# Two-layer adaptive-norm transformer with latent attention and a mixture of experts

A Trainium2 kernel in raw Bass, and a series of changes to it. Each change is traced through the code, then its result is given.

The kernel runs two transformer layers over 256 tokens on explicitly programmed engines, each layer with attention and 64 routed experts beside a shared one. SP streams weight chunks through a ring of five slots; PE waits on one `chunk_in` semaphore per slot and gives slots back through `chunk_used`, which ACT and DVE also read as a progress count. Adaptive-norm parameters come from `ada_step`: PE writes partial rows into `bank[7]`, ACT copies them to `ada_row`, and `ada_columns` sums them into columns that DVE adds to biases in `mod`. Expert weights alternate between two buffers per pair of experts, and PE, ACT and DVE pass each pair along by semaphores counted by pair number.

## The inputs

The reference program's inputs, by name, type and shape:

~~~text
x: float32 [1, 256, 1024]
c: float32 [1, 1024]
pos: int32 [1, 256]
ada_w: float32 [2, 1024, 6144]
ada_b: float32 [2, 6144]
norm1_g: float32 [2, 1024]
norm2_g: float32 [2, 1024]
a_w_qkv: float32 [1, 1024, 3072]
a_q_norm: float32 [1, 64]
a_k_norm: float32 [1, 64]
a_w_o: float32 [1, 1024, 1024]
kv_ada_w: float32 [1024, 2048]
kv_ada_b: float32 [2048]
kv_norm_g: float32 [1024]
kv_w_down: float32 [1024, 288]
kv_latent_norm: float32 [256]
kv_w_uk: float32 [256, 1024]
kv_w_uv: float32 [256, 1024]
kv_k_norm: float32 [96]
b_w_dq: float32 [1, 1024, 384]
b_q_latent_norm: float32 [1, 384]
b_w_uq: float32 [1, 384, 1536]
b_q_norm: float32 [1, 96]
b_w_o: float32 [1, 1024, 1024]
moe_w_router: float32 [2, 1024, 64]
moe_router_bias: float32 [2, 64]
moe_w_gate_up: float32 [2, 64, 1024, 512]
moe_w_down: float32 [2, 64, 256, 1024]
moe_shared_gate_up: float32 [2, 1024, 512]
moe_shared_down: float32 [2, 256, 1024]
~~~

## The kernel

This version passes the check below. Parts that the changes do not touch are left out, as marked.

~~~python
from contextlib import ExitStack
import numpy as np
import concourse.bass as bass
from concourse import mybir
P = 128
F32 = mybir.dt.float32
F32R = mybir.dt.float32r
I32 = mybir.dt.int32
ALU = mybir.AluOpType
ACT = mybir.ActivationFunctionType
AX_X = mybir.AxisListType.X
N = 256
NT = N // P
D = 1024
KT = D // P
H = 16
HD = 64
QR = 384
KVR = 256
ROPE = 32
QK = HD + ROPE
QW = 4 * QK
E = 64
G = 8
TOPG = 4
TOPK = 6
FE = 256
ROUTED_SCALE = 2.5
THETA = 10000.0
EPS = 1e-6
C = 64
FIRST_ADA = 8
OVER = 24
ITEMS = E + OVER
ADA_COL = 256
MASKED = -1e30
PI = float(np.float32(3.1415925))
RING = 5
CH = 2048
SC = 3 * P
CO, _at = {}, 0
for _name, _n in (("ident", P), ("tri", P), ("ones", P), ("logcount", SC), ("causal", SC), ("slot1", C),
                  ("iota", OVER), ("inv", ROPE // 2), ("halves", 2), ("row", 1), ("eps", 1), ("halfpi", 1)):
    CO[_name] = (_at, _at + _n)
    _at += _n
NCONST = _at
VR, _at = {}, 0
for _name, _n in (("ada_b", 96), ("norm1_g", 16), ("norm2_g", 16), ("kv_ada_b", 16), ("kv_norm_g", 8),
                  ("c", 8), ("b_q_latent_norm", 3), ("kv_latent_norm", 2), ("a_q_norm", 1),
                  ("a_k_norm", 1), ("b_q_norm", 1), ("kv_k_norm", 1)):
    VR[_name] = (_at, _at + _n)
    _at += _n
NROWS = _at
NROWS_B = NROWS - P
def constants():
    c = np.zeros((P, NCONST), np.float32)
    q = np.arange(P)[:, None]
    k = np.arange(P)[None, :]
    def put(name, value):
        c[:, CO[name][0]:CO[name][1]] = value
    put("ident", q == k)
    put("tri", q < k)
    put("ones", 1.0)
    dist = np.concatenate([q - k, q + P - k, q - k], axis=1)
    seen = (dist <= 128).astype(np.int64) + (dist % 4 == 0) + (dist % 16 == 0)
    put("logcount", np.where((dist >= 0) & (seen > 0), np.log(np.maximum(seen, 1)), MASKED))
    put("causal", np.where(dist >= 0, 0.0, MASKED))
    put("slot1", np.arange(1, C + 1)[None, :])
    put("iota", np.arange(OVER)[None, :])
    put("inv", np.power(np.float32(THETA), -np.arange(ROPE // 2, dtype=np.float32) / (ROPE // 2))[None, :])
    put("row", q)
    put("halves", (q // 64) == np.arange(2)[None, :])
    put("eps", EPS)
    put("halfpi", np.pi / 2)
    return c
def build(nc: bass.Bass, t: dict, out: bass.AP):
    with ExitStack() as ctx:
        sems = {}
        def sem(name):
            if name not in sems:
                sems[name] = ctx.enter_context(nc.semaphore(name))
            return sems[name]
        def sb(name, shape, dt=F32, scope=ctx):
            return scope.enter_context(nc.sbuf_tensor(name, shape, dt))
        bank = [ctx.enter_context(nc.psum_tensor(f"bank{i}", [P, 512], F32)) for i in range(8)]
# ... lines 86 to 96 left out
        bias_row = sb("bias_row", [P, 2, E])
        ropeg = sb("ropeg", [P, 2, ROPE])
        pos_q = sb("pos_q", [P, NT], I32)
        pos_qf = sb("pos_qf", [P, NT])
# ... lines 101 to 106 left out
        eps_c = cst[:, CO["eps"][0]:CO["eps"][1]]
        def const(name, rows=P):
            return cst[0:rows, CO[name][0]:CO[name][1]]
        def col(name, i=0, n=1, rows=P):
            return vcol[0:rows, VR[name][0] + i:VR[name][0] + i + n]
# ... lines 112 to 142 left out
                def in_kT(*shape):
                    n = int(np.prod(shape))
                    v = flat_kT[:, at[0]:at[0] + n]
                    at[0] += n
                    names = "abcd"[:len(shape)]
                    return v.rearrange(f"p ({' '.join(names)}) -> p {' '.join(names)}", **dict(zip(names, shape)))
# ... lines 149 to 155 left out
            def hs_row(r):
                return hs_rs[:, r, :, :].rearrange("p t h -> p (t h)")
            hkvT = qT[:, 0:8, :]
        with ExitStack() as moe:
# ... lines 160 to 192 left out
            w_gu_1 = [sb(f"w_gu_1{u}", [P, KT, 2 * FE], scope=moe) for u in range(2)]
        w_gu, w_dn = [w_gu_0, w_gu_1], [w_dn_0, w_dn_1]
        junk = sb("junk", [P, D])
        def rows_loads():
            loads = []
            for name in ("ada_b", "norm1_g", "norm2_g", "kv_ada_b", "kv_norm_g", "c", "b_q_latent_norm", "kv_latent_norm"):
                r0, r1 = VR[name]
                src = t[name]
                if len(src.shape) == 2:
                    src = src.rearrange("l (k p) -> (l k) p", p=P)
                else:
                    src = src.rearrange("(k p) -> k p", p=P)
                tile, off = (rows_a, 0) if r0 < P else (rows_b, P)
                loads.append((tile[r0 - off:r1 - off, :], src))
            for name, n, reps in (("a_q_norm", HD, 2), ("a_k_norm", HD, 2), ("b_q_norm", QK, 1), ("kv_k_norm", QK, 1)):
                src = t[name] if len(t[name].shape) == 2 else t[name].rearrange("(a n) -> a n", a=1)
                r = VR[name][0] - P
                for rep in range(reps):
                    loads.append((rows_b[r:r + 1, rep * n:rep * n + n], src))
            return loads
        ROWS_IN = 16 * len(rows_loads())
        chunks = []
        def chunk(name, src, k, n):
            chunks.append((name, src, k, n))
        def by_rows(w):
            return w.rearrange("(k p) n -> p k n", p=P)
        def ada_chunk(n):
            src, j = (t["ada_w"][n // 24], n % 24) if n < 48 else (t["kv_ada_w"], n - 48)
            chunk(("ada", n), by_rows(src)[:, :, j * 256:(j + 1) * 256], KT, 256)
        ada_by_qkv = [FIRST_ADA + 2 * c for c in range(12)]
        at_head = FIRST_ADA + 24
        ada_by_pair = [[at_head + 3 * g, at_head + 3 * g + 2] if g % 2 == 0 else [at_head + 3 * g + 1] for g in range(H // 2)]
        for n in range(FIRST_ADA):
            ada_chunk(n)
        for j in range(12):
            chunk(("qkv", 0, j), by_rows(t["a_w_qkv"][0])[:, :, j * 256:(j + 1) * 256], KT, 256)
            for n in (0, 1):
                ada_chunk(ada_by_qkv[j] + n)
        for g in range(H // 2):
            for n in ada_by_pair[g]:
                ada_chunk(n)
                ada_chunk(n + 1)
        for l in range(2):
            if l == 1:
                kvd = by_rows(t["kv_w_down"])
                chunk(("kvd", 1, 0), kvd[:, :, 0:KVR], KT, KVR)
                chunk(("kvd", 1, 1), kvd[:, :, KVR:KVR + ROPE], KT, ROPE)
                dq = by_rows(t["b_w_dq"][0])
                chunk(("dq", 1, 0), dq[:, :, 0:256], KT, 256)
                chunk(("dq", 1, 1), dq[:, :, 256:QR], KT, QR - 256)
                chunk(("uk", 1, 0), by_rows(t["kv_w_uk"]), 2, D)
                for j in range(4):
                    chunk(("uq", 1, j), by_rows(t["b_w_uq"][0])[:, :, j * QW:(j + 1) * QW], 3, QW)
                chunk(("uv", 1, 0), by_rows(t["kv_w_uv"]), 2, D)
            wo = by_rows(t["a_w_o"][0] if l == 0 else t["b_w_o"][0])
            for j in range(4):
                chunk(("wo", l, j), wo[:, :, j * 256:(j + 1) * 256], KT, 256)
# ... lines 250 to 254 left out
        def slot(name):
            i = number[name]
            _, _, k, n = chunks[i]
            return ring[:, i % RING, 0:k * n].rearrange("p (k n) -> p k n", k=k)
        def link(eng, ins):
            s = sem("chain_" + eng[0])
            eng[1] += 1
            ins.then_inc(s, 1)
            eng[2].wait_ge(s, eng[1])
        block = ctx.enter_context(nc.Block())
        @block.sync
        def _(sp):
            def load_chunks(names):
                for name in names:
                    i = number[name]
                    _, src, k, n = chunks[i]
                    if i >= RING:
                        sp.wait_ge(sem("chunk_used"), i - RING + 1)
                    sp.dma_start(slot(name), src).then_inc(sem(f"chunk_in{i % RING}"), 16)
            def pair_loads(l, i, which, e0, e1, last_user):
                for half in range(2):
                    if last_user is not None:
                        sp.wait_ge(sem(f"gu_done{l}"), 2 * last_user + 1 + half)
                    for u, e in ((0, e0), (1, e1)):
                        ks = slice(half * KT // 2, (half + 1) * KT // 2)
                        sp.dma_start(w_gu[which][u][:, ks, :], gu_src[l](e)[:, ks, :]).then_inc(sem(f"gu_in{l}{which}{half}"), 16)
                if which == 1 and last_user is None:
                    sp.wait_ge(sem("chunk_used"), number[("sgu", l, 1)] + 1)
                for u, e in ((0, e0), (1, e1)):
                    if last_user is not None:
                        sp.wait_ge(sem(f"down_done{l}"), 2 * last_user + 1 + u)
                    sp.dma_start(w_dn[which][u][:, :, :], dn_src[l](e)).then_inc(sem(f"dn_in{l}{which}{u}"), 16)
            gu_all = t["moe_w_gate_up"].rearrange("l e (k p) n -> l p e k n", p=P)
            dn_all = t["moe_w_down"].rearrange("l e (k p) n -> l p e k n", p=P)
            gu_src = [lambda e, l=l: gu_all[l][:, bass.ds(e, 1), :, :].rearrange("p e k n -> p (e k) n") for l in range(2)]
            dn_src = [lambda e, l=l: dn_all[l][:, bass.ds(e, 1), :, :].rearrange("p e k n -> p (e k) n") for l in range(2)]
            order = [c[0] for c in chunks]
            cut = [number[("sdn", 0, 0)] + 1, len(order)]
            done = 0
            for l in range(2):
                before_wo = number[("wo", l, 0)]
                if l == 0:
                    load_chunks(order[0:before_wo])
                    done = before_wo
                else:
                    sp.wait_ge(sem("x_new"), 2)
                pair_loads(l, 0, 0, 0, 1, None)
                load_chunks(order[done:cut[l]])
                done = cut[l]
                if l == 0:
                    ahead = order[done:done + RING]
                sp.wait_ge(sem("x_new"), 2 * l + 1)
                pair_loads(l, 1, 1, 2, 3, None)
                with sp.Fori(1, E // 4) as d:
                    pair_loads(l, 2 * d, 0, 4 * d, 4 * d + 1, 2 * d - 2)
                    pair_loads(l, 2 * d + 1, 1, 4 * d + 2, 4 * d + 3, 2 * d - 1)
                sp.wait_ge(sem("table"), l + 1)
                trips = sp.value_load(tab_i[0:1, OVER:OVER + 1], min_val=E // 2, max_val=ITEMS // 2)
                def overflow(i, n, last_user):
                    e0 = sp.value_load(tab_i[0:1, bass.ds(n, 1)], min_val=0, max_val=E - 1)
                    e1 = sp.value_load(tab_i[0:1, bass.ds(n + 1, 1)], min_val=0, max_val=E - 1)
                    pair_loads(l, i, 0, e0, e1, last_user)
# ... lines 317 to 321 left out
                if l == 0:
                    load_chunks(ahead)
                    done += RING
            sp.wait_ge(sem("x_new"), 4)
            sp.dma_start(out.rearrange("b (t p) d -> p (b t) d", p=P), x[:, :, :]).then_inc(sem("stored"), 16)
            sp.wait_ge(sem("stored"), 16)
        @block.tensor
        def _(pe):
            def use(name):
                i = number[name]
                pe.wait_ge(sem(f"chunk_in{i % RING}"), 16 * (i // RING + 1))
                return slot(name)
            def used(ins):
                ins.then_inc(sem("chunk_used"), 1)
            def mm(o, a, b, first, last):
                return nc.tensor.matmul(o, a, b, start=first, stop=last)
            def tr(o, a, rows=P):
                return nc.tensor.transpose(o, a, const("ident")[0:rows, 0:rows])
            def norm_transposes(n):
                pe.wait_ge(sem("xn_ready"), 2 * n + 2)
                for j in range(4):
                    for kk in range(2):
                        for ti in range(NT):
                            k = 2 * j + kk
                            last = tr(bank[j][:, kk * N + ti * P:kk * N + (ti + 1) * P], xn[:, ti, k * P:(k + 1) * P])
                    last.then_inc(sem("xT_ps"), 1)
                pe.wait_ge(sem("hT_dve"), 2 * (n + 1))
                pe.wait_ge(sem("hT_act"), 2 * (n + 1))
            ada_next = [0]
            def ada_columns():
                n = ada_next[0]
                pe.wait_ge(sem("row_sb"), n // 2)
                for m in range(2):
                    c = ADA_COL + 2 * (n - 2) + m
                    last = mm(bank[7][:, c:c + 3:2], ada_row[:, m * P:(m + 1) * P], const("halves"), True, True)
                return last
            def ada_step():
                if ada_next[0]:
                    ada_columns()
                n = ada_next[0]
                both = [use(("ada", n)), use(("ada", n + 1))]
                for k in range(0, KT, 2):
                    for piece in range(2):
                        for odd in range(2):
                            r = 64 * piece + 32 * odd
                            last = mm(bank[7][r:r + 1, 0:256], csilu[:, k + odd:k + odd + 1], both[piece][:, k + odd, :],
                                      k == 0, k == KT - 2)
                        if k == KT - 2:
                            used(last)
                ada_next[0] += 2
            def gates(l):
                for g in range(2):
                    pe.wait_ge(sem("diag"), 2 * l + g + 1)
                    for half in range(2):
                        b = bank[half]
                        mm(b[:, :], const("ones"), diag[:, 4 * half:4 * half + 4, :].rearrange("p k n -> p (k n)"), True, True)\
                            .then_inc(sem("gate_ps"), 1)
                    pe.wait_ge(sem("gate_sb"), 2 * (2 * l + g) + 2)
            def attention(l, q_of, k_of):
                heads, pairs = H * l, H // 2 * l
                def scores(g):
                    if g >= 2:
                        pe.wait_ge(sem("s_ready"), heads + 2 * g - 2)
                    for c0, c1, kn in ((0, P, P), (P, SC, N)):
                        for h in (2 * g, 2 * g + 1):
                            last = mm(bank[h % 4][:, c0:c1], q_of(h)[:, c0:c0 + P], k_of(h)[:, 0:kn], True, True)
                    last.then_inc(sem("s_ps"), 1)
                def p_transposes(h):
                    pe.wait_ge(sem("p_norm"), heads + h + 1)
                    if h >= 2:
                        pe.wait_ge(sem("pT_sb"), heads + h - 1)
                    for c in range(3):
                        last = tr(bank[4 + h % 2][:, c * P:(c + 1) * P], p_sb[:, h % 4, c * P:(c + 1) * P])
                    last.then_inc(sem("pT_ps"), 1)
                def values(g):
                    pe.wait_ge(sem("pT_sb"), heads + 2 * g + 2)
                    if g >= 1:
                        pe.wait_ge(sem("o_sb"), pairs + g)
                    for q, c, ti in ((0, 0, 0), (1, 1, 0), (1, 2, 1)):
                        for u, h in enumerate((2 * g, 2 * g + 1)):
                            last = mm(bank[6][u * HD:(u + 1) * HD, q * P:(q + 1) * P], v_sb[:, ti, h * HD:(h + 1) * HD],
                                      pT_sb[:, h % 4, c * P:(c + 1) * P], c < 2, c != 1)
                    last.then_inc(sem("o_ps"), 1)
# ... lines 405 to 426 left out
            def experts(l):
# ... lines 428 to 437 left out
                def shared_gate_up(j):
                    w = use(("sgu", l, j))
                    for f in range(2):
                        for k in range(KT):
                            last = mm(bank[6 + j][:, f * N:(f + 1) * N], w[:, k, f * P:(f + 1) * P], hT[:, k, :],
                                      k == 0, k == KT - 1)
                    used(last)
# ... lines 445 to 448 left out
                mm(bank[4][:, E:2 * E], const("ones"), chosen[:, 0, :], True, False)
                mm(bank[4][:, E:2 * E], const("tri"), chosen[:, 1, :], False, True).then_inc(sem("ranks"), 1)
                for ti in range(NT):
                    last = mm(bank[5][0:E, 0:1], chosen[:, ti, :], const("ones")[:, 0:1], ti == 0, ti == NT - 1)
# ... lines 453 to 457 left out
                mm(bank[5][0:E, 6:7], const("ones")[0:E, 0:E], flag[:, 0:1], False, True)
                mm(bank[5][0:1, 8:9], flag[:, 3:4], const("ones")[0:E, 0:1], True, True).then_inc(sem("places"), 1)
                pe.wait_ge(sem("slots"), l + 1)
                pe.wait_ge(sem("sh_g"), l + 1)
# ... lines 462 to 469 left out
                for ti in range(NT):
                    o = bank[7][:, ti * OVER:(ti + 1) * OVER]
                    for c in range(3):
                        mm(o, rtT[:, 0, ti * P:(ti + 1) * P], onehot[:, c, :], c == 0, False)
                    mm(o, const("ones")[0:E, :], onehot[:, 3, :], False, True)
                for ti in range(NT):
                    mm(bank[7][:, 64 + ti * OVER:64 + (ti + 1) * OVER], rtT[:, 1, ti * P:(ti + 1) * P], onehot[:, 4, :],
                       True, True)
                mm(bank[7][0:1, 128:128 + OVER], const("row")[0:E, :], onehot[:, 4, :], True, True)\
                    .then_inc(sem("over_ps"), 1)
                w = use(("sdn", l, 0))
                pe.wait_ge(sem("h_act"), 2 * l + 2)
                pe.wait_ge(sem("h_dve"), 2 * l + 2)
                for ti in range(NT):
                    for half in range(2):
                        for f in range(2):
                            last = nc.tensor.matmul(bank[2 * ti + half][:, :], sh_h[:, f, ti * P:(ti + 1) * P],
                                                    w[:, f, half * 512:(half + 1) * 512], start=f == 0, stop=False,
                                                    skip_group_check=True)
                used(last)
                pe.wait_ge(sem("table"), l + 1)
                def gate_up(p, which, turn):
                    pe.wait_ge(sem(f"xg_ready{l}"), p + 1)
                    pe.wait_ge(sem(f"st_ready{l}"), p + 1)
                    for half in range(2):
                        pe.wait_ge(sem(f"gu_in{l}{which}{half}"), 32 * turn)
                        for k in range(half * KT // 2, (half + 1) * KT // 2):
                            for u in range(2):
                                last = mm(bank[5][u * C:(u + 1) * C, :], xg[:, k, u * C:(u + 1) * C], w_gu[which][u][:, k, :],
                                          k == 0, k == KT - 1)
                        last.then_inc(sem(f"gu_done{l}"), 1)
                def scatter(count, stop):
                    pe.wait_ge(sem(f"y_act{l}"), 2 * count)
                    pe.wait_ge(sem(f"y_dve{l}"), count)
                    for ti in range(NT):
                        for half in range(2):
                            for y in (y_hi, y_lo):
                                last = nc.tensor.matmul(bank[2 * ti + half][:, :], st[:, ti * P:(ti + 1) * P],
                                                        y[:, half * 512:(half + 1) * 512], start=False,
                                                        stop=stop and y is y_lo, skip_group_check=True)
                    return last
                def gather(count):
                    pe.wait_ge(sem(f"sel_ready{l}"), count)
                    for k in range(KT):
                        b = bank[4 if k < 4 else 7]
                        for ti in range(NT):
                            last = mm(b[:, (k % 4) * P:(k % 4 + 1) * P], h_tok[:, ti, k * P:(k + 1) * P],
                                      sel[:, ti, :, :].rearrange("p u c -> p (u c)"), ti == 0, ti == NT - 1)
                    last.then_inc(sem(f"gath_done{l}"), 1)
                def middle(p):
                    pe.wait_ge(sem(f"hh_ready{l}"), p + 1)
                    for f in range(2):
                        last = tr(bank[6][:, f * P:(f + 1) * P], hh[:, f * P:(f + 1) * P])
                    last.then_inc(sem(f"hhT_done{l}"), 1)
                def weights_transposed(p):
                    pe.wait_ge(sem(f"selw_ready{l}"), p + 1)
                    for ti in range(NT):
                        last = tr(bank[5][:, ti * P:(ti + 1) * P], selw[:, ti, :, :].rearrange("p u c -> p (u c)"))
                    last.then_inc(sem(f"stT_done{l}"), 1)
                def down(p, which, turn):
                    pe.wait_ge(sem(f"hhT_sb{l}"), p + 1)
                    for u in range(2):
                        pe.wait_ge(sem(f"dn_in{l}{which}{u}"), 16 * turn)
                    for half in range(2):
                        if half == 1:
                            pe.wait_ge(sem(f"xg_ready{l}"), p + 2)
                        for f in range(2):
                            for u in range(2):
                                ins = mm(bank[6 + half][u * C:(u + 1) * C, :], hhT[:, f, u * C:(u + 1) * C],
                                         w_dn[which][u][:, f, half * 512:(half + 1) * 512], f == 0, f == 1)
                                if half == 1 and f == 1:
                                    ins.then_inc(sem(f"down_done{l}"), 1)
                gather(1)
                trips = pe.value_load(tab_i[0:1, OVER:OVER + 1], min_val=E // 2, max_val=ITEMS // 2)
                def pair(p, which, turn):
                    gate_up(p, which, turn)
                    scatter(p + 1, False)
                    middle(p)
                    gather(p + 2)
                    weights_transposed(p)
                    down(p, which, turn)
                with pe.Fori(0, E // 4) as d:
                    pair(2 * d, 0, d + 1)
                    pair(2 * d + 1, 1, d + 1)
                with pe.If(trips > E // 2):
                    with pe.Fori(E // 2, trips) as p:
                        pair(p, 0, p - E // 2 + E // 4 + 1)
                scatter(trips + 1, True).then_inc(sem("routed"), 1)
            pe.wait_ge(sem("rows_in"), ROWS_IN)
            pe.wait_ge(sem("const_in"), 16)
            tr(bank[7][:, 0:P], rows_a[:, :])
            nc.tensor.transpose(bank[7][:, P:NROWS], rows_b[0:NROWS_B, :], const("ident")[0:NROWS_B, 0:NROWS_B])\
                .then_inc(sem("vcol_ps"), 1)
            pe.wait_ge(sem("csilu"), 1)
            for n in range(FIRST_ADA // 2):
                ada_step()
            ada_columns().then_inc(sem("ada_ps"), 1)
            norm_transposes(0)
            def qk_transposes(c):
                pe.wait_ge(sem("qkv_sb"), c + 1)
                if c >= 2:
                    pe.wait_ge(sem("qkT_sb"), c - 1)
                for b2 in range(2):
                    for ti in range(NT):
                        last = tr(bank[4 + c % 2][:, b2 * N + ti * P:b2 * N + (ti + 1) * P],
                                  qkn[:, c % 3, ti * N + b2 * P:ti * N + (b2 + 1) * P])
                last.then_inc(sem("qkT_ps"), 1)
            for c in range(12):
                w = use(("qkv", 0, c))
                if c >= 4:
                    pe.wait_ge(sem("qkv_sb"), c - 3)
                for ti in range(NT):
                    for k in range(KT):
                        last = mm(bank[c % 4][:, ti * N:(ti + 1) * N], hT[:, k, ti * P:(ti + 1) * P], w[:, k, :],
                                  k == 0, k == KT - 1)
                used(last)
                ada_step()
                if 2 <= c < 10:
                    qk_transposes(c - 2)
            pe.wait_ge(sem("qkv_sb"), 12)
            pe.wait_ge(sem("qkT_sb"), 8)
            pair = lambda tt: (lambda h: tt[HD * (h % 2):HD * (h % 2) + HD, h // 2, :])
            attention(0, pair(qT), pair(kT))
            norm_transposes(1)
            experts(0)
            norm_transposes(2)
            for i, (name, b, n) in enumerate(((("kvd", 1, 0), 4, KVR), (("kvd", 1, 1), 5, ROPE), (("dq", 1, 0), 6, 256),
                                              (("dq", 1, 1), 7, QR - 256))):
                w = use(name)
                src = hkvT if name[0] == "kvd" else hT
                for ti in range(NT):
                    for k in range(KT):
                        last = mm(bank[b][:, ti * n:(ti + 1) * n], src[:, k, ti * P:(ti + 1) * P], w[:, k, :],
                                  k == 0, k == KT - 1)
                used(last)
            pe.wait_ge(sem("lat_n"), 1)
            for kk in range(2):
# ... lines 607 to 609 left out
            def up(name, src, kn, n, banks):
                w = use(name)
                for ti in range(NT):
                    for half, b in enumerate(banks[ti]):
                        for k in range(kn):
                            last = mm(bank[b][:, 0:n], src[:, k, ti * P:(ti + 1) * P], w[:, k, half * n:(half + 1) * n],
                                      k == 0, k == kn - 1)
                used(last)
# ... lines 618 to 638 left out
            for g in range(8):
                pe.wait_ge(sem("qk_norm"), g // 2 + 2)
                for side, (src, b) in enumerate(((q_sb, 0), (k_sb, 2))):
                    if g >= 2:
                        pe.wait_ge(sem("mT_act" if side == 0 else "mT_dve"), g - 1)
                    for hh_ in range(2):
                        for ti in range(NT):
# ... lines 646 to 656 left out
        def _(act):
            A = ["act", 0, act]
            def after(name):
                act.wait_ge(sem("chunk_used"), number[name] + 1)
            def copy(o, i, **kw):
                return nc.scalar.activation(o, i, ACT.Copy, **kw)
# ... lines 663 to 669 left out
            for l in range(2):
                act.dma_start(bias_row[:, l, :], t["moe_router_bias"][l:l + 1, :].broadcast_to([P, E])).then_inc(sem("small_in"), 16)
            act.dma_start(ropeg[:, 0, :], t["b_q_norm"][0:1, HD:QK].broadcast_to([P, ROPE])).then_inc(sem("small_in"), 16)
            act.dma_start(ropeg[:, 1, :], t["kv_k_norm"].rearrange("(a n) -> a n", a=1)[:, HD:QK].broadcast_to([P, ROPE]))\
               .then_inc(sem("small_in"), 16)
            act.dma_start(pos_k[:, :], t["pos"].broadcast_to([P, N])).then_inc(sem("small_in"), 16)
            act.dma_start(pos_q[:, :], t["pos"].rearrange("b (t p) -> p (b t)", p=P), allow_slow_non_contiguous=True).then_inc(sem("small_in"), 16)
            act.wait_ge(sem("vcol"), 1)
            nc.scalar.activation(csilu[:, :], col("c", 0, 8), ACT.Silu).then_inc(sem("csilu"), 1)
            def ada_rows(n):
                after(("ada", n + 1))
                copy(ada_row[:, :], bank[7][:, 0:256]).then_inc(sem("row_sb"), 1)
            def gates(l):
                for g in range(2):
                    if l == 1 and g == 0:
                        act.wait_ge(sem("x_new"), 2)
                    for half in range(2):
                        act.wait_ge(sem("gate_ps"), 2 * (2 * l + g) + half + 1)
                        copy(gate[:, g, half * 512:(half + 1) * 512], bank[half][:, :]).then_inc(sem("gate_sb"), 1)
            def norm(n, outs):
                if n == 0:
                    act.wait_ge(sem("x_in"), 16)
                else:
                    act.wait_ge(sem("x_new"), n)
                for ti in range(NT):
                    link(A, nc.scalar.activation(junk[:, :], x[:, ti, :], ACT.Square, accum_out=small[:, ti:ti + 1]))
                nc.scalar.activation(small[:, 2:4], small[:, 0:2], ACT.Sqrt, bias=eps_c, scale=1.0 / D)\
                    .then_inc(sem("x_rt"), 1)
                act.wait_ge(sem("amp"), 1 if n == 0 else 2)
                for j in (1, 3):
                    act.wait_ge(sem("xT_ps"), 4 * n + j + 1)
                    for a, s0, dst in outs:
                        for kk in range(2):
                            k = 2 * j + kk
                            last = nc.scalar.activation(dst[:, k, :], bank[j][:, kk * N:(kk + 1) * N], ACT.Identity,
                                                        bias=mod[:, s0 + k:s0 + k + 1], scale=amp[:, a, k:k + 1])
                    last.then_inc(sem("hT_act"), 1)
# ... lines 707 to 731 left out
            def experts(l):
# ... lines 733 to 735 left out
                for j in (0, 2):
                    act.wait_ge(sem("h_ps"), 4 * l + j + 1)
                    copy(h_tok[:, j // 2, 0:512], bank[j][:, :]).then_inc(sem("h_act"), 1)
                after(("sgu", l, 0))
                nc.scalar.activation(sh_g[:, :, :].rearrange("p f n -> p (f n)"), bank[6][:, :], ACT.Silu)\
                    .then_inc(sem("sh_g"), 1)
                def gathered(count):
                    act.wait_ge(sem(f"gath_done{l}"), count)
                    for b, k in ((7, 4), (4, 0)):
                        last = copy(xg[:, k:k + 4, :].rearrange("p k c -> p (k c)"), bank[b][:, :])
                    last.then_inc(sem(f"xg_ready{l}"), 1)
                act.wait_ge(sem("table"), l + 1)
                gathered(1)
                trips = act.value_load(tab_i[0:1, OVER:OVER + 1], min_val=E // 2, max_val=ITEMS // 2)
                with act.Fori(0, trips) as p:
                    act.wait_ge(sem(f"gu_done{l}"), 2 * p + 2)
                    nc.scalar.activation(sg[:, :], bank[5][:, 0:FE], ACT.Silu).then_inc(sem(f"silu_done{l}"), 1)
                    gathered(p + 2)
                    act.wait_ge(sem(f"st_ready{l}"), p + 2)
                    act.wait_ge(sem(f"down_done{l}"), 2 * p + 2)
                    for half in range(2):
                        copy(y_hi[:, half * 512:(half + 1) * 512], bank[6 + half][:, :], scale=w_slot[:, :])\
                            .then_inc(sem(f"y_act{l}"), 1)
            for n in range(0, FIRST_ADA, 2):
                ada_rows(n)
            norm(0, ((0, 0, hT),))
            for c in range(12):
                if c < 8:
                    after(("qkv", 0, c))
                    if c >= 2:
                        act.wait_ge(sem("ssq"), c - 1)
                    nc.scalar.activation(sq[:, c % 2, :], bank[c % 4][:, :], ACT.Square).then_inc(sem("sq"), 1)
                ada_rows(ada_by_qkv[c])
                if c < 8:
                    act.wait_ge(sem("ssq"), c + 1)
                    nc.scalar.activation(srt[:, c, :], ssq[:, c, :], ACT.Sqrt, bias=eps_c, scale=1.0 / HD)\
                        .then_inc(sem("srt"), 1)
                if 2 <= c < 10:
                    b = c - 2
                    act.wait_ge(sem("qkT_ps"), b + 1)
                    src = bank[4 + b % 2][:, :]
                    if b < 4:
                        copy(qT[:, 2 * b:2 * b + 2, :].rearrange("p k n -> p (k n)"), src, scale=qk_gain[:, 0:1])\
                            .then_inc(sem("qkT_sb"), 1)
                    else:
                        copy(kT[:, 2 * b - 8:2 * b - 6, :].rearrange("p k n -> p (k n)"), src).then_inc(sem("qkT_sb"), 1)
            attention(0)
# ... lines 783 to 790 left out
            for ti in range(NT):
                nc.scalar.activation(junk[:, 512 + ti * ROPE:512 + (ti + 1) * ROPE], kpe[:, ti, :], ACT.Square, accum_out=small[:, 12 + ti:13 + ti])
                link(A, nc.scalar.activation(junk[:, 0:KVR], lat_kv[:, ti, :], ACT.Square, accum_out=small[:, 8 + ti:9 + ti]))
            nc.scalar.activation(small[:, 14:16], small[:, 8:10], ACT.Sqrt, bias=eps_c, scale=1.0 / KVR)\
# ... lines 795 to 818 left out
            def qk_root(n):
                act.wait_ge(sem("qk_ss"), n + 1)
                r = slice(0, 32) if n == 0 else slice(8 * n - 8, 8 * n)
                nc.scalar.activation(hs_row(3 if n == 0 else 2)[:, r], hs_row(1 if n == 0 else 0)[:, r], ACT.Sqrt, bias=eps_c,
                                     scale=1.0 / QK).then_inc(sem("qk_rt"), 1)
# ... lines 824 to 845 left out
        def _(dve):
            V = ["dve", 0, dve]
            v = nc.vector
            def after(name):
                dve.wait_ge(sem("chunk_used"), number[name] + 1)
            def flat(a):
                return a.rearrange("p a b -> p (a b)")
# ... lines 853 to 863 left out
            def modulation(biases, amps):
                for (b0, bn, bias) in biases:
                    last = v.tensor_tensor(mod[:, b0:b0 + bn], bank[7][:, ADA_COL + b0:ADA_COL + b0 + bn], bias, ALU.add)
                link(V, last)
                for a, s0, g in amps:
                    last = v.scalar_tensor_tensor(out=amp[:, a, :], in0=mod[:, s0:s0 + 8], scalar=1.0, in1=g, op0=ALU.add,
                                                  op1=ALU.mult)
                last.then_inc(sem("amp"), 1)
# ... lines 872 to 874 left out
            def gate_diagonal(l, g):
                s0 = 48 * l + (16 if g == 0 else 40)
                if 2 * l + g:
                    dve.wait_ge(sem("gate_ps"), 2 * (2 * l + g))
                v.tensor_tensor(diag[:, :, :], const("ident").unsqueeze(1).broadcast_to([P, KT, P]),
                                mod[:, s0:s0 + 8].unsqueeze(2).broadcast_to([P, KT, P]), ALU.mult)\
                    .then_inc(sem("diag"), 1)
            def norm(n, outs):
                dve.wait_ge(sem("x_rt"), n + 1)
                link(V, v.reciprocal(small[:, 4:6], small[:, 2:4]))
                for ti in range(NT):
                    v.tensor_scalar(xn[:, ti, :], x[:, ti, :], small[:, 4 + ti:5 + ti], None, ALU.mult)\
                        .then_inc(sem("xn_ready"), 1)
                for j in (0, 2):
                    dve.wait_ge(sem("xT_ps"), 4 * n + j + 1)
                    for a, s0, dst in outs:
                        for kk in range(2):
                            k = 2 * j + kk
                            last = v.tensor_scalar(dst[:, k, :], bank[j][:, kk * N:(kk + 1) * N], amp[:, a, k:k + 1],
                                                   mod[:, s0 + k:s0 + k + 1], ALU.mult, ALU.add)
                    last.then_inc(sem("hT_dve"), 1)
# ... lines 896 to 945 left out
            def experts(l):
# ... lines 947 to 999 left out
                def of_pair(table, p):
                    return table[:, :, bass.ds(2 * p, 2)].unsqueeze(3).broadcast_to([P, NT, 2, C])
                def select(p):
                    v.tensor_tensor(sel[:, :, :, :], slot1, of_pair(slot_of, p), ALU.is_equal)\
                        .then_inc(sem(f"sel_ready{l}"), 1)
# ... lines 1005 to 1033 left out
                with dve.Fori(0, trips) as p:
# ... lines 1035 to 1045 left out
                    v.tensor_reduce(w_slot[:, :], bank[5][:, 0:N], AX_X, ALU.add)
                    v.tensor_scalar(st[:, :], bank[5][:, 0:N], 0.0, None, ALU.is_gt).then_inc(sem(f"st_ready{l}"), 1)
                    dve.wait_ge(sem(f"st_ready{l}"), p + 2)
                    for half in range(2):
# ... lines 1050 to 1093 left out
            link(V, v.scalar_tensor_tensor(out=a3, in0=a2, scalar=-1.0, in1=a2, op0=ALU.mult, op1=ALU.max))
            v.tensor_scalar(a3, a3, -1.0, float(np.pi / 2), ALU.mult, ALU.add).then_inc(sem("angles"), 1)
            norm(2, ((2, 48, hT), (4, 96, hkvT)))
            after(("kvd", 1, 0))
            link(V, v.tensor_copy(flat(lat_kv[:, :, :]), bank[4][:, :]))
            after(("kvd", 1, 1))
            v.tensor_copy(flat(kpe[:, :, :]), bank[5][:, 0:NT * ROPE]).then_inc(sem("lat_raw"), 1)
            after(("dq", 1, 1))
            link(V, v.tensor_copy(lat_q[:, :, 0:256], bank[6][:, :].rearrange("p (t n) -> p t n", t=NT)))
# ... lines 1103 to 1113 left out
            def rotate(a, b, s, c, shape):
                names = "abc"[:len(shape) - 1]
                sizes = dict(zip(names, shape[1:]))
                r = [rt[:, n, 0:int(np.prod(shape[1:]))].rearrange(f"p ({' '.join(names)}) -> p {' '.join(names)}", **sizes)
                     for n in range(4)]
                for n, (m, f) in enumerate(((a, c), (b, s), (a, s), (b, c))):
                    last = v.tensor_tensor(r[n], m, f, ALU.mult)
                link(V, last)
                v.tensor_tensor(a, r[0], r[1], ALU.subtract)
                link(V, v.tensor_tensor(b, r[2], r[3], ALU.add))
# ... lines 1124 to 1134 left out
            def q_norm(j):
                dve.wait_ge(sem("qk_rt"), j + 2)
                r = slice(8 * j, 8 * j + 8)
                link(V, v.reciprocal(hs_row(4)[:, r], hs_row(2)[:, r]))
                qj = q_sb[:, :, 4 * j:4 * j + 4, :]
                v.tensor_tensor(qj, qj, hs_row(4)[:, r].rearrange("p (t h) -> p t h", t=NT).unsqueeze(3)
                                .broadcast_to([P, NT, 4, QK]), ALU.mult).then_inc(sem("qk_norm"), 1)
            def k_norm():
                dve.wait_ge(sem("qk_rt"), 1)
                link(V, v.reciprocal(hs_row(5), hs_row(3)))
                for ti in range(NT):
                    kn = k_sb[:, ti, :, 0:HD]
                    v.tensor_tensor(kn, kn, hs_rs[:, 5, ti, :].unsqueeze(2).broadcast_to([P, H, HD]), ALU.mult)
                    last = v.tensor_tensor(k_sb[:, ti, :, HD:QK], kpe[:, ti:ti + 1, :].broadcast_to([P, H, ROPE]),
                                           hs_rs[:, 5, ti, :].unsqueeze(2).broadcast_to([P, H, ROPE]), ALU.mult)
                last.then_inc(sem("qk_norm"), 1)
# ... lines 1151 to 1177 left out
        def _(pool):
            nc.gpsimd.memset(rows_b[:, :], 0.0).then_inc(sem("rows_zero"), 1)
_INS = ["x", "c", "pos", "ada_w", "ada_b", "norm1_g", "norm2_g", "a_w_qkv", "a_q_norm", "a_k_norm", "a_w_o", "kv_ada_w",
# ... lines 1181 to 1183 left out
def kernel(**inputs):
# ... lines 1185 to 1188 left out
    for name in _INS + ["consts"]:
        a = np.ascontiguousarray(constants() if name == "consts" else inputs[name])
        arrays[f"in_{name}"] = a
        tensors[name] = nc.dram_tensor(f"in_{name}", a.shape, mybir.dt.from_np(a.dtype), kind="ExternalInput").ap()
    out = nc.dram_tensor("out", (1, N, D), F32, kind="ExternalOutput").ap()
# ... lines 1194 to 1197 left out
~~~

## The check

Each version is built for the chip and then run in the instruction-level simulator with its race detector on. The run must end, and the outputs must be finite and agree with the reference within bounds. A version can fail by a data race (a PSUM bank conflict among them), a semaphore race, a deadlock, NaN or inf, wrong values, a read of memory that it has not written, or a refusal by the build. The simulator fills memory that was never written with NaN and refuses most reads of bytes that still belong to an earlier tile.

## Change 1, to the kernel above

~~~diff
--- before.py
+++ after.py
@@ -40,7 +40,7 @@
 SC = 3 * P
 CO, _at = {}, 0
 for _name, _n in (("ident", P), ("tri", P), ("ones", P), ("logcount", SC), ("causal", SC), ("slot1", C),
-                  ("iota", OVER), ("inv", ROPE // 2), ("halves", 2), ("row", 1), ("eps", 1), ("halfpi", 1)):
+                  ("iota", OVER), ("inv", ROPE // 2), ("row", 1), ("eps", 1), ("halfpi", 1)):
     CO[_name] = (_at, _at + _n)
     _at += _n
 NCONST = _at
@@ -69,7 +69,6 @@
     put("iota", np.arange(OVER)[None, :])
     put("inv", np.power(np.float32(THETA), -np.arange(ROPE // 2, dtype=np.float32) / (ROPE // 2))[None, :])
     put("row", q)
-    put("halves", (q // 64) == np.arange(2)[None, :])
     put("eps", EPS)
     put("halfpi", np.pi / 2)
     return c
@@ -219,19 +218,18 @@
         def ada_chunk(n):
             src, j = (t["ada_w"][n // 24], n % 24) if n < 48 else (t["kv_ada_w"], n - 48)
             chunk(("ada", n), by_rows(src)[:, :, j * 256:(j + 1) * 256], KT, 256)
-        ada_by_qkv = [FIRST_ADA + 2 * c for c in range(12)]
+        ada_by_qkv = [[FIRST_ADA + 2 * c, FIRST_ADA + 2 * c + 1] for c in range(12)]
         at_head = FIRST_ADA + 24
-        ada_by_pair = [[at_head + 3 * g, at_head + 3 * g + 2] if g % 2 == 0 else [at_head + 3 * g + 1] for g in range(H // 2)]
+        ada_by_pair = [[at_head + 3 * g + m for m in range(3)] for g in range(H // 2)]
         for n in range(FIRST_ADA):
             ada_chunk(n)
         for j in range(12):
             chunk(("qkv", 0, j), by_rows(t["a_w_qkv"][0])[:, :, j * 256:(j + 1) * 256], KT, 256)
-            for n in (0, 1):
-                ada_chunk(ada_by_qkv[j] + n)
+            for n in ada_by_qkv[j]:
+                ada_chunk(n)
         for g in range(H // 2):
             for n in ada_by_pair[g]:
                 ada_chunk(n)
-                ada_chunk(n + 1)
         for l in range(2):
             if l == 1:
                 kvd = by_rows(t["kv_w_down"])
@@ -350,25 +348,20 @@
             ada_next = [0]
             def ada_columns():
                 n = ada_next[0]
-                pe.wait_ge(sem("row_sb"), n // 2)
+                pe.wait_ge(sem("row_sb"), n)
                 for m in range(2):
-                    c = ADA_COL + 2 * (n - 2) + m
-                    last = mm(bank[7][:, c:c + 3:2], ada_row[:, m * P:(m + 1) * P], const("halves"), True, True)
+                    c = ADA_COL + 2 * (n - 1) + m
+                    last = mm(bank[7][:, c:c + 1], ada_row[:, m * P:(m + 1) * P], const("ones")[:, 0:1], True, True)
                 return last
             def ada_step():
                 if ada_next[0]:
                     ada_columns()
-                n = ada_next[0]
-                both = [use(("ada", n)), use(("ada", n + 1))]
-                for k in range(0, KT, 2):
-                    for piece in range(2):
-                        for odd in range(2):
-                            r = 64 * piece + 32 * odd
-                            last = mm(bank[7][r:r + 1, 0:256], csilu[:, k + odd:k + odd + 1], both[piece][:, k + odd, :],
-                                      k == 0, k == KT - 2)
-                        if k == KT - 2:
-                            used(last)
-                ada_next[0] += 2
+                w = use(("ada", ada_next[0]))
+                for k in range(KT):
+                    r = 32 * (k % 4)
+                    last = mm(bank[7][r:r + 1, 0:256], csilu[:, k:k + 1], w[:, k, :], k < 4, k >= 4)
+                used(last)
+                ada_next[0] += 1
             def gates(l):
                 for g in range(2):
                     pe.wait_ge(sem("diag"), 2 * l + g + 1)
@@ -583,7 +576,8 @@
                         last = mm(bank[c % 4][:, ti * N:(ti + 1) * N], hT[:, k, ti * P:(ti + 1) * P], w[:, k, :],
                                   k == 0, k == KT - 1)
                 used(last)
-                ada_step()
+                for _ in ada_by_qkv[c]:
+                    ada_step()
                 if 2 <= c < 10:
                     qk_transposes(c - 2)
             pe.wait_ge(sem("qkv_sb"), 12)
@@ -677,7 +671,7 @@
             act.wait_ge(sem("vcol"), 1)
             nc.scalar.activation(csilu[:, :], col("c", 0, 8), ACT.Silu).then_inc(sem("csilu"), 1)
             def ada_rows(n):
-                after(("ada", n + 1))
+                after(("ada", n))
                 copy(ada_row[:, :], bank[7][:, 0:256]).then_inc(sem("row_sb"), 1)
             def gates(l):
                 for g in range(2):
@@ -756,7 +750,7 @@
                     for half in range(2):
                         copy(y_hi[:, half * 512:(half + 1) * 512], bank[6 + half][:, :], scale=w_slot[:, :])\
                             .then_inc(sem(f"y_act{l}"), 1)
-            for n in range(0, FIRST_ADA, 2):
+            for n in range(FIRST_ADA):
                 ada_rows(n)
             norm(0, ((0, 0, hT),))
             for c in range(12):
@@ -765,11 +759,12 @@
                     if c >= 2:
                         act.wait_ge(sem("ssq"), c - 1)
                     nc.scalar.activation(sq[:, c % 2, :], bank[c % 4][:, :], ACT.Square).then_inc(sem("sq"), 1)
-                ada_rows(ada_by_qkv[c])
+                ada_rows(ada_by_qkv[c][0])
                 if c < 8:
                     act.wait_ge(sem("ssq"), c + 1)
                     nc.scalar.activation(srt[:, c, :], ssq[:, c, :], ACT.Sqrt, bias=eps_c, scale=1.0 / HD)\
                         .then_inc(sem("srt"), 1)
+                ada_rows(ada_by_qkv[c][1])
                 if 2 <= c < 10:
                     b = c - 2
                     act.wait_ge(sem("qkT_ps"), b + 1)
~~~

The change handles the ada chunks one per `ada_step` instead of two, sums each chunk's rows with the `ones` column in place of `halves`, and re-cuts the chunk and `ada_rows` schedules to match. Two things are to be checked: whether PE's `ada_step` calls before `norm_transposes(0)` use every chunk ACT's first `ada_rows` loop awaits, and whether all rows of `ada_row` summed by `ones` belong to one chunk.

`FIRST_ADA` is 8, so `for n in range(FIRST_ADA // 2):` runs four steps that now take one chunk each: chunks 0 to 3. `ada_columns().then_inc(sem("ada_ps"), 1)` follows with n = 4 and fills columns 262 and 263 of `bank[7]`; the calls inside the steps filled 256 to 261, and the opening transposes cover only 0 to 168. `norm(0, ((0, 0, hT),))` takes its shift from `mod` columns 0 to 7 and `gate_diagonal` its first gate from 16, so the scale is columns 8 to 15. `modulation` reads those from `bank[7]` columns 264 to 271, which belong to chunks 4 to 7 and which nothing has written.

The rows hold: one `w` feeds rows 0, 32, 64 and 96, so `ones` sums a single chunk.

There is also a circle. ACT stands at `ada_rows(4)` for `chunk_used` 5, while PE in `norm_transposes(0)` needs `xn_ready`, which follows ACT's later `norm(0)`. The read is met first: `ada_ps` is raised before PE enters that wait, and DVE can still move.

Verdict: it reads memory that it has not written, or goes out of bounds.

Result: the version read memory that it had not written, or went out of bounds.

~~~text
RuntimeError: Attempt to read data for psum tensor bank7 (id: 8) accessed memory that's partially uninitialized
~~~

## Change 2, to the kernel above

~~~diff
--- before.py
+++ after.py
@@ -40,7 +40,7 @@
 SC = 3 * P
 CO, _at = {}, 0
 for _name, _n in (("ident", P), ("tri", P), ("ones", P), ("logcount", SC), ("causal", SC), ("slot1", C),
-                  ("iota", OVER), ("inv", ROPE // 2), ("halves", 2), ("row", 1), ("eps", 1), ("halfpi", 1)):
+                  ("iota", OVER), ("inv", ROPE // 2), ("row", 1), ("eps", 1), ("halfpi", 1)):
     CO[_name] = (_at, _at + _n)
     _at += _n
 NCONST = _at
@@ -69,7 +69,6 @@
     put("iota", np.arange(OVER)[None, :])
     put("inv", np.power(np.float32(THETA), -np.arange(ROPE // 2, dtype=np.float32) / (ROPE // 2))[None, :])
     put("row", q)
-    put("halves", (q // 64) == np.arange(2)[None, :])
     put("eps", EPS)
     put("halfpi", np.pi / 2)
     return c
@@ -219,19 +218,18 @@
         def ada_chunk(n):
             src, j = (t["ada_w"][n // 24], n % 24) if n < 48 else (t["kv_ada_w"], n - 48)
             chunk(("ada", n), by_rows(src)[:, :, j * 256:(j + 1) * 256], KT, 256)
-        ada_by_qkv = [FIRST_ADA + 2 * c for c in range(12)]
+        ada_by_qkv = [[FIRST_ADA + 2 * c, FIRST_ADA + 2 * c + 1] for c in range(12)]
         at_head = FIRST_ADA + 24
-        ada_by_pair = [[at_head + 3 * g, at_head + 3 * g + 2] if g % 2 == 0 else [at_head + 3 * g + 1] for g in range(H // 2)]
+        ada_by_pair = [[at_head + 3 * g + m for m in range(3)] for g in range(H // 2)]
         for n in range(FIRST_ADA):
             ada_chunk(n)
         for j in range(12):
             chunk(("qkv", 0, j), by_rows(t["a_w_qkv"][0])[:, :, j * 256:(j + 1) * 256], KT, 256)
-            for n in (0, 1):
-                ada_chunk(ada_by_qkv[j] + n)
+            for n in ada_by_qkv[j]:
+                ada_chunk(n)
         for g in range(H // 2):
             for n in ada_by_pair[g]:
                 ada_chunk(n)
-                ada_chunk(n + 1)
         for l in range(2):
             if l == 1:
                 kvd = by_rows(t["kv_w_down"])
@@ -350,25 +348,20 @@
             ada_next = [0]
             def ada_columns():
                 n = ada_next[0]
-                pe.wait_ge(sem("row_sb"), n // 2)
+                pe.wait_ge(sem("row_sb"), n)
                 for m in range(2):
-                    c = ADA_COL + 2 * (n - 2) + m
-                    last = mm(bank[7][:, c:c + 3:2], ada_row[:, m * P:(m + 1) * P], const("halves"), True, True)
+                    c = ADA_COL + 2 * (n - 1) + m
+                    last = mm(bank[7][:, c:c + 1], ada_row[:, m * P:(m + 1) * P], const("ones")[:, 0:1], True, True)
                 return last
             def ada_step():
                 if ada_next[0]:
                     ada_columns()
-                n = ada_next[0]
-                both = [use(("ada", n)), use(("ada", n + 1))]
-                for k in range(0, KT, 2):
-                    for piece in range(2):
-                        for odd in range(2):
-                            r = 64 * piece + 32 * odd
-                            last = mm(bank[7][r:r + 1, 0:256], csilu[:, k + odd:k + odd + 1], both[piece][:, k + odd, :],
-                                      k == 0, k == KT - 2)
-                        if k == KT - 2:
-                            used(last)
-                ada_next[0] += 2
+                w = use(("ada", ada_next[0]))
+                for k in range(KT):
+                    r = 32 * (k % 4)
+                    last = mm(bank[7][r:r + 1, 0:256], csilu[:, k:k + 1], w[:, k, :], k < 4, k >= 4)
+                used(last)
+                ada_next[0] += 1
             def gates(l):
                 for g in range(2):
                     pe.wait_ge(sem("diag"), 2 * l + g + 1)
@@ -561,7 +554,7 @@
             nc.tensor.transpose(bank[7][:, P:NROWS], rows_b[0:NROWS_B, :], const("ident")[0:NROWS_B, 0:NROWS_B])\
                 .then_inc(sem("vcol_ps"), 1)
             pe.wait_ge(sem("csilu"), 1)
-            for n in range(FIRST_ADA // 2):
+            for n in range(FIRST_ADA):
                 ada_step()
             ada_columns().then_inc(sem("ada_ps"), 1)
             norm_transposes(0)
@@ -583,7 +576,8 @@
                         last = mm(bank[c % 4][:, ti * N:(ti + 1) * N], hT[:, k, ti * P:(ti + 1) * P], w[:, k, :],
                                   k == 0, k == KT - 1)
                 used(last)
-                ada_step()
+                for _ in ada_by_qkv[c]:
+                    ada_step()
                 if 2 <= c < 10:
                     qk_transposes(c - 2)
             pe.wait_ge(sem("qkv_sb"), 12)
@@ -677,7 +671,7 @@
             act.wait_ge(sem("vcol"), 1)
             nc.scalar.activation(csilu[:, :], col("c", 0, 8), ACT.Silu).then_inc(sem("csilu"), 1)
             def ada_rows(n):
-                after(("ada", n + 1))
+                after(("ada", n))
                 copy(ada_row[:, :], bank[7][:, 0:256]).then_inc(sem("row_sb"), 1)
             def gates(l):
                 for g in range(2):
@@ -756,7 +750,7 @@
                     for half in range(2):
                         copy(y_hi[:, half * 512:(half + 1) * 512], bank[6 + half][:, :], scale=w_slot[:, :])\
                             .then_inc(sem(f"y_act{l}"), 1)
-            for n in range(0, FIRST_ADA, 2):
+            for n in range(FIRST_ADA):
                 ada_rows(n)
             norm(0, ((0, 0, hT),))
             for c in range(12):
@@ -765,11 +759,12 @@
                     if c >= 2:
                         act.wait_ge(sem("ssq"), c - 1)
                     nc.scalar.activation(sq[:, c % 2, :], bank[c % 4][:, :], ACT.Square).then_inc(sem("sq"), 1)
-                ada_rows(ada_by_qkv[c])
+                ada_rows(ada_by_qkv[c][0])
                 if c < 8:
                     act.wait_ge(sem("ssq"), c + 1)
                     nc.scalar.activation(srt[:, c, :], ssq[:, c, :], ACT.Sqrt, bias=eps_c, scale=1.0 / HD)\
                         .then_inc(sem("srt"), 1)
+                ada_rows(ada_by_qkv[c][1])
                 if 2 <= c < 10:
                     b = c - 2
                     act.wait_ge(sem("qkT_ps"), b + 1)
~~~

The change gives each `ada_step` one ada chunk, spread over four rows of `bank[7]` and summed with `ones`, and adjusts the schedules and step counts on PE and ACT. Two things are to be checked: whether the rows of `bank[7][:, 0:256]` copied to `ada_row` sum to exactly one chunk's product, and whether `ada_step` and `ada_rows` agree chunk by chunk through `chunk_used` and `row_sb`.

In `ada_step`, `r = 32 * (k % 4)` sends k 0 to 3 to rows 0, 32, 64 and 96 with start set, and k 4 to 7 add to those rows. All eight products use one `w`. The kernel above sums all 128 rows by `halves` with only these four rows written by its steps, so the others add zero there, and the diff writes none of them. The `ones` column therefore gives one chunk, at `ADA_COL + 2 * (n - 1) + m`.

Eight opening steps raise `chunk_used` to 8, and ACT's eight calls await 1 to 8. In the qkv loop, chunks 8 + 3c, 9 + 3c and 10 + 3c are loaded and used in that order, and the two `ada_rows` calls await 10 + 3c and 11 + 3c. `row_sb` >= n holds chunk n's matmuls until chunk n - 1 is copied. By the Trainium skill's TensorE page matmuls complete in program order, so `ada_row` is read before chunk n's count lets ACT overwrite it. ACT raises `sq` for c before both calls, and the first call, which PE's second step needs, precedes the wait for `ssq` c + 1, so no circle forms in the printed lines. `ada_by_pair` lists 32 to 55 once each.

Verdict: it passes the check.

Result: the version passed the check.

## Change 3, on top of change 2

~~~diff
--- before.py
+++ after.py
@@ -275,13 +275,13 @@
                         sp.wait_ge(sem(f"gu_done{l}"), 2 * last_user + 1 + half)
                     for u, e in ((0, e0), (1, e1)):
                         ks = slice(half * KT // 2, (half + 1) * KT // 2)
-                        sp.dma_start(w_gu[which][u][:, ks, :], gu_src[l](e)[:, ks, :]).then_inc(sem(f"gu_in{l}{which}{half}"), 16)
+                        sp.dma_start(w_gu[which][u][:, ks, :], gu_src[l](e)[:, ks, :]).then_inc(sem(f"gu_in{l}{half}"), 16)
                 if which == 1 and last_user is None:
                     sp.wait_ge(sem("chunk_used"), number[("sgu", l, 1)] + 1)
                 for u, e in ((0, e0), (1, e1)):
                     if last_user is not None:
                         sp.wait_ge(sem(f"down_done{l}"), 2 * last_user + 1 + u)
-                    sp.dma_start(w_dn[which][u][:, :, :], dn_src[l](e)).then_inc(sem(f"dn_in{l}{which}{u}"), 16)
+                    sp.dma_start(w_dn[which][u][:, :, :], dn_src[l](e)).then_inc(sem(f"dn_in{l}{u}"), 16)
             gu_all = t["moe_w_gate_up"].rearrange("l e (k p) n -> l p e k n", p=P)
             dn_all = t["moe_w_down"].rearrange("l e (k p) n -> l p e k n", p=P)
             gu_src = [lambda e, l=l: gu_all[l][:, bass.ds(e, 1), :, :].rearrange("p e k n -> p (e k) n") for l in range(2)]
@@ -481,14 +481,14 @@
                                                     skip_group_check=True)
                 used(last)
                 pe.wait_ge(sem("table"), l + 1)
-                def gate_up(p, which, turn):
+                def gate_up(p, w_gu):
                     pe.wait_ge(sem(f"xg_ready{l}"), p + 1)
                     pe.wait_ge(sem(f"st_ready{l}"), p + 1)
                     for half in range(2):
-                        pe.wait_ge(sem(f"gu_in{l}{which}{half}"), 32 * turn)
+                        pe.wait_ge(sem(f"gu_in{l}{half}"), 32 * p + 32)
                         for k in range(half * KT // 2, (half + 1) * KT // 2):
                             for u in range(2):
-                                last = mm(bank[5][u * C:(u + 1) * C, :], xg[:, k, u * C:(u + 1) * C], w_gu[which][u][:, k, :],
+                                last = mm(bank[5][u * C:(u + 1) * C, :], xg[:, k, u * C:(u + 1) * C], w_gu[u][:, k, :],
                                           k == 0, k == KT - 1)
                         last.then_inc(sem(f"gu_done{l}"), 1)
                 def scatter(count, stop):
@@ -519,34 +519,34 @@
                     for ti in range(NT):
                         last = tr(bank[5][:, ti * P:(ti + 1) * P], selw[:, ti, :, :].rearrange("p u c -> p (u c)"))
                     last.then_inc(sem(f"stT_done{l}"), 1)
-                def down(p, which, turn):
+                def down(p, w_dn):
                     pe.wait_ge(sem(f"hhT_sb{l}"), p + 1)
                     for u in range(2):
-                        pe.wait_ge(sem(f"dn_in{l}{which}{u}"), 16 * turn)
+                        pe.wait_ge(sem(f"dn_in{l}{u}"), 16 * p + 16)
                     for half in range(2):
                         if half == 1:
                             pe.wait_ge(sem(f"xg_ready{l}"), p + 2)
                         for f in range(2):
                             for u in range(2):
                                 ins = mm(bank[6 + half][u * C:(u + 1) * C, :], hhT[:, f, u * C:(u + 1) * C],
-                                         w_dn[which][u][:, f, half * 512:(half + 1) * 512], f == 0, f == 1)
+                                         w_dn[u][:, f, half * 512:(half + 1) * 512], f == 0, f == 1)
                                 if half == 1 and f == 1:
                                     ins.then_inc(sem(f"down_done{l}"), 1)
                 gather(1)
                 trips = pe.value_load(tab_i[0:1, OVER:OVER + 1], min_val=E // 2, max_val=ITEMS // 2)
-                def pair(p, which, turn):
-                    gate_up(p, which, turn)
+                def pair(p, w_gu, w_dn):
+                    gate_up(p, w_gu)
                     scatter(p + 1, False)
                     middle(p)
                     gather(p + 2)
                     weights_transposed(p)
-                    down(p, which, turn)
+                    down(p, w_dn)
                 with pe.Fori(0, E // 4) as d:
-                    pair(2 * d, 0, d + 1)
-                    pair(2 * d + 1, 1, d + 1)
+                    pair(2 * d, w_gu[0], w_dn[0])
+                    pair(2 * d + 1, w_gu[1], w_dn[1])
                 with pe.If(trips > E // 2):
                     with pe.Fori(E // 2, trips) as p:
-                        pair(p, 0, p - E // 2 + E // 4 + 1)
+                        pair(p, w_gu[0], w_dn[0])
                 scatter(trips + 1, True).then_inc(sem("routed"), 1)
             pe.wait_ge(sem("rows_in"), ROWS_IN)
             pe.wait_ge(sem("const_in"), 16)
~~~

The change replaces the separate `gu_in` and `dn_in` semaphores of the two weight buffers with shared ones counted by pair number, and passes the buffers to `pair` directly. Two things are to be checked: whether `gu_in{l}{half}` reaching `32 * p + 32` means that all of pair `p`'s loads have landed, and whether each `pair` call, overflow included, reads the buffers that `pair_loads` filled for it.

For each half, `pair_loads` issues two loads of 16 increments on `gu_in{l}{half}`, so pair p's loads end at 32 * p + 32 if they finish in order. For layer 0, half 0, pair 1 is awaited at 64. SP issues pair 1's loads into `w_gu[1]`, enters its loop, and starts pair 2's loads into `w_gu[0]` once `gu_done0` is 1, which PE raises after half 0 of pair 0. SP does not wait for pair 1's loads before that, so both pairs can be in flight on `gu_in00`. The Trainium skill's DMA page says that a later transfer's engine completions can fill an earlier one's count on a shared semaphore. The value 64 can thus include pair 2's increments, and `gate_up` may read `w_gu[1]` before it has landed.

The buffers match: SP uses `which` 0 for pairs 2d and 1 for pairs 2d + 1, PE passes index 0 or 1 likewise, and overflow uses 0 on both sides.

`dn_in{l}{u}` is shared in the same way, but pair 1's `down` comes after its `gate_up`, so the wait on `gu_in00` is met first.

Verdict: it fails with a semaphore race.

Result: the version failed with a semaphore race.

~~~text
SemaphoreRace: PE (I-2264) waits for semaphore $106 gu_in00 >= 64, which can be met by SP (I-204) (incremented it to 48), SP (I-205) (incremented it to 64) and also by SP (I-231) (incremented it to 80), SP (I-238) (incremented it to 96): on hardware the wait may pass after either.
~~~
